# A change to a kernel

A Trainium2 kernel in Tile. Each change is traced through the code before it is run; then its result is given, and at the end why.

## The inputs

From the reference program:

~~~python
D_MODEL = 1024
BATCH = 1
SEQ = 1024
DEPTH = 1
HGRN_EXPAND = 128
HGRN_WIDTH = D_MODEL
HGRN_HEADS = HGRN_WIDTH // HGRN_EXPAND
HGRN_HEAD_V = HGRN_WIDTH // HGRN_HEADS
HGRN_CHUNK = 16
POOL_WINDOWS = (2, 4, 8, 16)
POOL_GROUPS = len(POOL_WINDOWS)
POOL_WIDTH = D_MODEL
POOL_GROUP_DIM = POOL_WIDTH // POOL_GROUPS
D_FF = 4 * D_MODEL
IN_COLS = 4 * HGRN_WIDTH + POOL_WIDTH + 2 * D_MODEL
DEEPNORM_ALPHA = (2.0 * DEPTH) ** 0.25
DEEPNORM_BETA = (8.0 * DEPTH) ** -0.25
LN_EPS = 1e-5
RMS_EPS = 1e-6
kernel_name = "hgrn2_multiscale_pool_gated_hybrid_deepnorm"
_drawn_inputs = setup_inputs
def setup_inputs(seed: int = 0) -> dict:
    key = jax.random.key(seed)
    ks = jax.random.split(key, 15)
    f32 = jnp.float32
    nrm = lambda k, s: jax.random.normal(k, s, f32)
    return {
        "x": nrm(ks[0], (BATCH, SEQ, D_MODEL)),
        "w_in": nrm(ks[1], (DEPTH, D_MODEL, IN_COLS)) * D_MODEL ** -0.5,
        "lb_logits": nrm(ks[2], (DEPTH + 1, HGRN_WIDTH)) * 0.5,
        "hgrn_norm_g": 1.0 + 0.05 * nrm(ks[3], (DEPTH, HGRN_WIDTH)),
        "w_a": nrm(ks[4], (DEPTH, HGRN_WIDTH, D_MODEL)) * HGRN_WIDTH ** -0.5,
        "w_pool": nrm(ks[5], (DEPTH, POOL_GROUPS, POOL_GROUP_DIM, POOL_GROUP_DIM)) * POOL_GROUP_DIM ** -0.5,
        "pool_scale": 1.0 + 0.05 * nrm(ks[6], (DEPTH, POOL_WIDTH)),
        "w_out": nrm(ks[7], (DEPTH, D_MODEL, D_MODEL)) * (D_MODEL ** -0.5) * DEEPNORM_BETA,
        "ln1_g": 1.0 + 0.05 * nrm(ks[8], (DEPTH, D_MODEL)),
        "ln1_b": 0.02 * nrm(ks[9], (DEPTH, D_MODEL)),
        "w_up": nrm(ks[10], (DEPTH, D_MODEL, D_FF)) * D_MODEL ** -0.5,
        "w_down": nrm(ks[11], (DEPTH, D_FF, D_MODEL)) * (D_FF ** -0.5) * DEEPNORM_BETA,
        "ln2_g": 1.0 + 0.05 * nrm(ks[12], (DEPTH, D_MODEL)),
        "ln2_b": 0.02 * nrm(ks[13], (DEPTH, D_MODEL)),
    }
def setup_inputs(seed=0):
    import zlib
    import numpy as np
    out = dict(_drawn_inputs(seed))
    spreads = {}
    factors = {'lb_logits': 6.24, 'hgrn_norm_g': 8.0, 'pool_scale': 4.593, 'ln1_b': 2.727, 'ln2_b': 2.755}
    for name, (base, spread) in spreads.items():
        noise = np.random.default_rng([zlib.crc32(name.encode()), seed]).standard_normal(out[name].shape)
        drawn = base * np.exp(spread * noise) if base else spread * noise
        out[name] = __import__('jax').numpy.asarray(drawn.astype(out[name].dtype))
    for name, factor in factors.items():
        out[name] = (out[name] * factor).astype(out[name].dtype)
    return out
~~~

## The kernel

This version passes the check below. Parts that the changes do not touch are left out, as marked.

~~~python
import math
from contextlib import ExitStack, contextmanager, nullcontext
import concourse.bass as bass
import concourse.tile as tile
from concourse import mybir
from concourse.masks import make_identity
from concourse._compat import with_exitstack
F32 = mybir.dt.float32
F32R = mybir.dt.float32r
U32 = mybir.dt.uint32
AF = mybir.ActivationFunctionType
ALU = mybir.AluOpType
# ... lines 13 to 20 left out
CH = HALF // P
# ... lines 22 to 66 left out
):
    nc = tc.nc
    V, A, G, PE = nc.vector, nc.scalar, nc.gpsimd, nc.tensor
# ... lines 70 to 76 left out
    stat = ctx.enter_context(tc.tile_pool(name="stat", bufs=1))
# ... lines 78 to 87 left out
    hg_tags = ["hg", "sc"]
    def ps_tile(tag="pj", bufs=4):
        if tag == "hg":
            hg_tags.append(hg_tags.pop(0))
            tag, bufs = hg_tags[-1], 1
        return pp.tile([P, HALF], F32, tag=tag, name=nm("ps_" + tag), bufs=bufs)
    def f(t):
        return t.bitcast(F32)
    def mm3(ps, terms):
        n = len(terms)
        for i, (wh, wl, xh, xl) in enumerate(terms):
            PE.matmul(ps, wh, xh, start=i == 0, stop=False)
            PE.matmul(ps, wh, xl, start=False, stop=False)
            PE.matmul(ps, wl, xh, start=False, stop=i == n - 1)
    def split_act(src):
        t = act_tile()
        hi, lo = t[:, 0], t[:, 1]
        A.copy(hi, src)
        V.tensor_sub(lo, src, f(hi))
        return hi, lo
    def split(src, tile_of):
        hi, lo = tile_of(), tile_of()
        A.copy(hi, src)
        V.tensor_sub(lo, src, f(hi))
        return hi, lo
    def split_into(t, src):
        hi = A.copy(t[:, 0], src)
        return V.tensor_sub(t[:, 1], src, f(t[:, 0])), hi
    ident = const.tile([P, P], F32, name="ident")
    make_identity(nc, ident)
    cmask = const.tile([P, 2, P], F32, name="cmask")
    G.memset(cmask, 1.0)
    G.affine_select(
        out=cmask[:, 0], in_=cmask[:, 0], compare_op=ALU.is_ge, fill=0.0, base=0,
        pattern=[[1, P]], channel_multiplier=-1,
    )
    for b in range(4):
        part = cmask[b * 32 : (b + 1) * 32, 1]
        G.affine_select(
            out=part, in_=part, compare_op=ALU.is_ge, fill=0.0, base=-32 * (3 - b),
            pattern=[[1, P]], channel_multiplier=-1,
        )
    eps_rms = const.tile([P, 1], F32, name="eps_rms")
    G.memset(eps_rms, RMS_EPS)
    eps_ln = const.tile([P, 1], F32, name="eps_ln")
    G.memset(eps_ln, LN_EPS)
    inv_n = const.tile([P, HALO], F32, name="inv_n")
    for i in range(HALO):
        G.memset(inv_n[:, i : i + 1], 1.0 / (i + 1))
    r = [None] * 8
    xp = {name: [None] * CH for name in ("a11", "a12", "a22", "s1", "s2", "s3", "s4")}
    made_last, made_hi, made_kp = {}, {}, {}
    @contextmanager
    def behind_parts(name):
        with tc.issue_after(made_last[name]), tc.issue_after(made_hi[name]):
            yield
    def transposed(tiles, off, kp, tag):
        ps = ps_tile(tag, 4 if tag == "pj" else 2)
        for c in range(CH):
            done = PE.transpose(ps[:, c * P : (c + 1) * P], tiles[c][:, off + kp * P : off + (kp + 1) * P], ident)
        return ps, done.ins
    def in_parts(name, kp, src):
        xp[name][kp] = act_tile()
        made_last[name], made_hi[name] = made_kp[name, kp] = [i.ins for i in split_into(xp[name][kp], src)]
    xt = [[None] * CH for _ in range(3)]
    def minus_sum(out, a, b):
        V.scalar_tensor_tensor(out, a, -1.0, b, ALU.mult, ALU.subtract)
    def first_tokens(name, *tags):
        for kp in range(CH):
            ps, _ = transposed(r[:CH], HALF if name == "a12" else 0, kp, tags[kp % len(tags)])
            in_parts(name, kp, ps)
# ... lines 159 to 165 stand in the diff
            t, x = act_tile(), xt[right][kp]
# ... lines 167 to 173 stand in the diff
        for kp in range(CH):
            if name in ("s3", "a22"):
                ps, done = transposed(r[CH:], HALF if name == "a22" else 0, kp, tags[kp % len(tags)])
                turned.append(done)
                if normal:
                    t = s[kp] if name == "s3" else half_act()
                    normed(t, ps, kp + CH * (name == "a22"))
                    ps = t
            if name == "s3":
                V.tensor_sub(s[kp], a11[kp], ps)
            elif name == "s1":
                V.tensor_add(a11[kp], s[kp], a11[kp])
            elif name == "s4":
                V.tensor_sub(a12[kp], a12[kp], s[kp])
            in_parts(name, kp, dict(s3=s, s2=s, s1=a11, s4=a12)[name][kp] if name != "a22" else ps)
            if name == "a22":
                V.tensor_sub(s[kp], ps, s[kp])
        return turned
    def prod(ps, w, name, first):
        wh, wl = w
        for k in range(CH):
            th, tl = xp[name][k][:, 0], xp[name][k][:, 1]
            with tc.high_priority(PRIO_WHOLE) if k else nullcontext():
# ... lines 197 to 203 stand in the diff
        rows_of = src[kh * HALF : (kh + 1) * HALF, :].rearrange("(k p) c -> p k c", p=P)
        done = nc.sync.dma_start(out=t, in_=rows_of[:, :, c : c + t.shape[2]])
        return t, done
    def wide_blocks(src, c1, tile_of):
        raw = [wide_block(src, kh, c1, tile_of().rearrange("p k n c -> p k (n c)"))[0] for kh in range(2)]
        return [raw[kh][:, :, n * P : (n + 1) * P] for kh in range(2) for n in range(2)]
    def loaded_blocks(src, c1, c2, done=None):
        raw = {}
        for i in ((0, 0), (1, 0), "t", (0, 1), (1, 1)):
            raw[i] = block_tile(), None
            if i != "t":
                raw[i] = wide_block(src, i[0], (c1, c2)[i[1]], raw[i][0])
        if done is not None:
            done.append(raw[1, 1][1])
        return [raw[i][0] for i in ((0, 0), (0, 1), (1, 0), (1, 1), "t")]
    def w_tile():
        return wq.tile([P, CH, P], F32R, tag="w", name=nm("w"), bufs=NW)
    hi_of, lo_of, last_act, last_add = [], [], [None], [None]
    def w_part(src):
        hi, lo = w_tile(), w_tile()
        hi_of.append(A.copy(hi, src).ins)
        lo_of.append(V.tensor_sub(lo, src, f(hi)).ins)
        return hi, lo
    @contextmanager
    def behind_weight(n=-1):
        with tc.issue_after(hi_of[n]), tc.issue_after(lo_of[n]):
            yield
    def noted(i):
        last_act[0] = i.ins
        return i
    def behind_act():
        return tc.issue_after(last_act[0])
    def behind_add():
        return tc.issue_after(last_add[0])
    n_c = [0]
    def c_wide(short=None):
        n_c[0] += short is None
        pool, n = (wq, 2) if (n_c[0] % 3 == 0 if short is None else short) else (ca, 4)
        return pool.tile([P, HALF + 2 * HALO], F32, tag="c", name=nm("c"), bufs=n)[:, : HALO + HALF]
    spare = []
    def c_tile(short=None):
        return spare.pop() if spare else c_wide(short)[:, HALO:]
    def c_soon():
        return c_tile(True)
    def c_late():
        return c_tile(False)
    def pair(raw, rooms, takes, pz_tag="pj", twin=False, pc_tag="pj", turned=False):
        b11, b12, b21, b22, t = raw if len(raw) == 5 else (*raw, None)
        c, ps = {}, {}
        def copied(room, ps):
            t = room()
            noted(A.copy(t, ps))
            return t
        def added(t, ps):
            last_add[0] = V.tensor_add(t, t, ps).ins
            return t
        def make_t3():
            c["t"] = block_tile() if t is None else t
            V.tensor_sub(c["t"], b22, b12)
        def t3():
            if twin:
                make_t3()
            return w_part(c["t"])
        def t2():
            if not twin:
                make_t3()
                make_t2()
            return w_part(b12)
        def make_t2():
            if turned:
# ... lines 274 to 276 left out
        def t4():
            if twin:
                make_t2()
            if turned:
# ... lines 281 to 284 left out
        def t1():
            if turned:
# ... lines 287 to 290 left out
        def p1(w):
            ps["a"] = ps_tile()
            prod(ps["a"], w, "a11", True)
            c[11] = copied(rooms[0], ps["a"])
        def p2(w):
            if pz_tag == "pj":
                ps["z"] = ps_tile()
            ps["c"] = ps_tile(pc_tag, 4 if pc_tag == "pj" else 2)
            prod(ps["c"], w, "a12", True)
        def p7(w):
            if pz_tag != "pj":
                ps["z"] = ps_tile(pz_tag, 2)
            prod(ps["z"], w, "s3", True)
            with tc.high_priority(PRIO):
                takes[0](added(c[11], ps["c"]))
                c[22] = copied(rooms[2], ps["z"])
        def p6(w):
            prod(ps["a"], w, "s2", False)
            with tc.high_priority(PRIO):
                c[21] = copied(rooms[1], ps["a"])
                if twin:
                    takes[2](added(c[21], ps["z"]))
        def p4(w):
            prod(ps["z"], w, "a22", False)
            if not twin:
                with tc.high_priority(PRIO):
                    takes[2](added(c[21], ps["z"]))
        def p5(w):
            prod(ps["a"], w, "s1", False)
            with tc.high_priority(PRIO):
                takes[3](added(c[22], ps["a"]))
        def p3(w):
            prod(ps["a"], w, "s4", False)
            with tc.high_priority(PRIO):
                takes[1](ps["a"])
        def t0():
            return w_part(b11)
        def b_21():
            return w_part(b21)
        def b_22():
            return w_part(b22)
        middle = (
            ((t3, p7), (t4, p4), (t2, p6), (t1, p5)) if twin else ((t2, p6), (t3, p7), (t1, p5), (t4, p4))
        )
        return tuple(
            ((operand,), ((operand, product),)) for operand, product in ((t0, p1), (b_21, p2), *middle, (b_22, p3))
        )
    turning = [iter(())]
    def run(*pairs, made=(), behind=()):
        for i, steps in enumerate(zip(*pairs)):
            made_now = list(made[i]) if made else []
            if made_now:
                made_now.pop(0)()
            with tc.issue_after(made_last[behind[i]]) if behind and behind[i] else nullcontext():
                ws = [{operand: operand() for operand in operands} for operands, _ in steps]
            for n in range(len(ws[0])):
                if made_now:
                    made_now.pop(0)()
                for w, (_, products) in zip(ws, steps):
                    operand, product = products[n]
                    product(w[operand])
                    next(turning[0], None)
    pending = []
    def finish_pending():
        while pending:
            pending.pop(0)()
    def run_ahead(steps):
        for (operand,), ((_, product),) in steps:
            w = operand()
            finish_pending()
            def product_and_turn(product=product, w=w):
                product(w)
# ... lines 363 to 376 stand in the diff
        with behind_parts("s3"):
            run(third[:1])
        run(*(p[3 : 5] for p in pairs), made=made[1:], behind=behind[1:])
        run(third[1:2])
        run(*(p[5 :] for p in pairs), made=made[3:], behind=behind[3:])
    def row_tile():
        return w_tile().rearrange("p k c -> p (k c)")
    def dram(name, width=HALF):
        return hd.tile([P, width], F32, tag=name, name=name)
    vd = [[dram(f"v{u}_{nh}", CH * HALF) for nh in range(2)] for u in range(2)]
    ca = ctx.enter_context(tc.tile_pool(name="ca", bufs=4, reuse_waits="tile"))
    wq = w_scope.enter_context(tc.tile_pool(name="wq", bufs=1, side="right", reuse_waits="tile"))
    with tc.tile_pool(name="xr", bufs=8, side="right", reuse_waits="tile") as xr:
        prm_r = xr.tile([48, P], F32, tag="prm", name="prm_r", bufs=1)
        nc.scalar.dma_start(out=prm_r[0:16, :], in_=lb_logits.rearrange("l (j p) -> (l j) p", p=P))
        nc.scalar.dma_start(out=prm_r[16:24, :], in_=hgrn_norm_g[0].rearrange("(j p) -> j p", p=P))
        nc.scalar.dma_start(out=prm_r[24:32, :], in_=pool_scale[0].rearrange("(j p) -> j p", p=P))
        nc.scalar.dma_start(out=prm_r[32:40, :], in_=ln1_g[0].rearrange("(j p) -> j p", p=P))
        nc.scalar.dma_start(out=prm_r[40:48, :], in_=ln1_b[0].rearrange("(j p) -> j p", p=P))
        prm = const.tile([P, 64], F32, name="prm")
        ps = ps_tile("hg", 2)
        def idle_products(n):
            for _ in range(n):
                done = PE.matmul(ps[:, P : 2 * P], ident, ident, start=True, stop=True)
            return done.ins
        g_col, pscale = prm[:, 16:24], prm[:, 24:32]
        gain_of, bias_of = ([prm[:, n + k : n + k + 1] for k in range(KT)] for n in (32, 40))
        lb = const.tile([P, 8], F32, name="lb")
        one_lb = const.tile([P, 8], F32, name="one_lb")
        e01 = const.tile([P, 16], F32, name="e01")
        x_rows = [xr.tile([P, CH, D], F32, name=f"x{u}", bufs=1) for u in range(2)]
        for t in range(8):
            r[t] = x_rows[t // CH][:, t % CH]
        xt[:] = (
            [xr.tile([P, HALF], F32, name=f"xt{i}", bufs=1) for i in range(CH)],
            [r[c][:, :HALF] for c in range(CH)], [r[c][:, HALF:] for c in range(CH)],
        )
        def load_x(u, w):
            rows_of = x2[u * HALF : (u + 1) * HALF, w].rearrange("(t p) c -> p t c", p=P)
            return nc.sync.dma_start(out=x_rows[u][:, :, w], in_=rows_of)
        def act_rows():
            return [f(act_tile()) for _ in range(2)]
        def wide_rows():
            return [xr.tile([P, CH, HALF], F32, tag="b", name=nm("b"), bufs=1)]
        def raw_tile_rows():
            return [block_tile((1, HALF)) for _ in range(4)]
        def load_block(tiles, kh, nh, ks=None):
            n = CH // len(tiles)
            for i, t in enumerate(tiles):
                k0, k1 = ks or (i * n, i * n + n)
                rows_of = w_in[kh * HALF + k0 * P : kh * HALF + k1 * P, 2 * D + nh * HALF : 2 * D + (nh + 1) * HALF]
                nc.sync.dma_start(out=t[:, k0:k1] if ks else t, in_=rows_of.rearrange("(k p) c -> p k c", p=P))
        def rows_of_block(tiles):
            return [t[:, k] for t in tiles for k in range(CH // len(tiles))]
        blocks = b11, b22, b21, b12 = wide_rows(), raw_tile_rows(), act_rows(), act_rows()
        for k0, k1 in ((0, 1), (1, 2), (2, 4)):
            load_x(0, slice(k0 * P, k1 * P))
            load_block(b11, 0, 0, (k0, k1))
        load_x(0, slice(HALF, D))
        load_block(b21, 1, 0)
        load_x(1, slice(0, HALF))
        load_block(b22, 1, 1)
        load_block(b12, 0, 1)
        last_x = load_x(1, slice(HALF, D))
        b11, b22, b21, b12 = (rows_of_block(t) for t in blocks)
        def parts(rows):
            return [split(row, row_tile) for row in rows]
        def three(ps, w, name, k, c, first):
            t = slice(c * P, (c + 1) * P)
            th, tl = xp[name][k][:, 0, t], xp[name][k][:, 1, t]
            PE.matmul(ps, th, w[k][0], start=first, stop=False, skip_group_check=True)
            PE.matmul(ps, th, w[k][1], start=False, stop=False, skip_group_check=True)
            PE.matmul(ps, tl, w[k][0], start=False, stop=k == CH - 1, skip_group_check=True)
# ... lines 450 to 457 left out
        def by_rows(w, name, take):
            for c in range(CH):
                ps = ps_tile("hg", 2)
# ... lines 461 to 481 left out
        def take_p4(c, ps):
            c21[c] = r[CH + c][:, HALF:]
            taken["a22", c] = V.tensor_add(c21[c], c22[c], ps).ins
        def take_p6(c, ps):
            made_last["p6"] = taken["s2", c] = V.tensor_add(c21[c], c21[c], ps).ins
# ... lines 487 to 495 left out
        def first_turned(kp, tag):
            banks[kp], done = transposed(r[:CH], 0, kp, tag)
            in_parts("a11", kp, banks[kp])
            return done
        def row_parts(kp, behind):
            lo_done, hi_done = made_kp["a11", behind]
            with tc.issue_after(lo_done), tc.issue_after(hi_done):
                w.extend(parts([b11[kp]]))
        def first_products(k, cs):
            th, tl = xp["a11"][k][:, 0], xp["a11"][k][:, 1]
            for t, wk in ((th, w[k][0]), (th, w[k][1]), (tl, w[k][0])):
                for c in cs:
                    done = PE.matmul(
                        chain[c], t[:, c * P : (c + 1) * P], wk, start=k == 0 and t is th and wk is w[k][0],
                        stop=k == CH - 1 and t is tl, skip_group_check=True,
                    )
            return done.ins
# ... lines 513 to 516 left out
        turned = first_turned(0, "tr")
        with tc.issue_after(turned):
            done = idle_products(IDLE_PRODUCTS[1])
        with tc.issue_after(done):
            done = first_products(0, (0, 1))
        with tc.issue_after(done):
            first_turned(1, "tr")
            row_parts(1, 0)
            first_products(0, (2, 3))
            done = PE.transpose(ps[:, 0:48], prm_r, ident[0:48, 0:48]).ins
        V.tensor_copy(prm[:, 0:48], ps[:, 0:48])
        with tc.issue_after(done):
            done = first_products(1, (0, 1))
        with tc.issue_after(done):
            first_turned(2, "hg")
            row_parts(2, 2)
            first_turned(3, "hg")
# ... lines 534 to 538 left out
        with behind_parts("a11"):
# ... lines 540 to 546 left out
            V.tensor_scalar(one_lb, lb, -1.0, 1.0, ALU.mult, ALU.add)
# ... lines 548 to 550 left out
        with tc.issue_after(done):
            first_tokens("a12", "tr")
# ... lines 553 to 556 left out
        with behind_parts("a11"):
            w = parts(b21)
        second_tokens("s3", "tr")
# ... lines 560 to 564 left out
        second_tokens("a22", "tr")
        c22_rooms = iter(r[CH:])
        by_rows(w, "s3", copied(c22, lambda: next(c22_rooms)[:, :HALF]))
        with behind_parts("s3"):
# ... lines 569 to 572 left out
        second_tokens("s2")
# ... lines 574 to 576 left out
        with tc.issue_after(taken["a22", 1]):
            second_tokens("s1")
        onto_chain(w, "s2", False, take_p6)
        with tc.issue_after(taken["a22", 1]):
# ... lines 581 to 587 left out
        with tc.issue_after(taken["s2", 1]):
            second_tokens("s4")
        onto_chain(w, "s1", False, take_p5)
        with behind_parts("s1"):
            w = parts(b22)
        onto_chain(w, "s4", False, take_p3)
# ... lines 594 to 599 left out
    osd = {name: [dram(f"{name}_{kp}") for kp in range(CH)] for name in ("s1", "s2", "s3", "s4")}
# ... lines 601 to 605 left out
        raw = [block_tile((HALF,)) for _ in range(2)]
# ... lines 607 to 614 left out
    def o_operand(name, queue=None):
        where = dict(a11=lambda kp: od[kp][0], a12=lambda kp: od[kp + CH][0], a22=lambda kp: od[kp + CH][1])
        for kp in range(CH):
# ... lines 618 to 621 left out
            if queue is None:
                last_load[0] = load.ins
            split_into(xp[name][kp], t)
    FIRST = {(0, 0): ("s3", "s2", "s4"), (0, 1): ("s1",), (1, 0): (), (1, 1): ()}
    ONTO = {(0, 0): (), (0, 1): ("s3", "s2", "s4"), (1, 0): ("s4",), (1, 1): ("s2", "s1", "s4")}
# ... lines 627 to 637 left out
    with tc.tile_pool(name="tmp", bufs=1, side="right", reuse_waits="tile") as tmp:
# ... lines 639 to 651 left out
        def small(tag, shape, bufs=2):
# ... lines 653 to 655 left out
        def head_inputs(h, behind=()):
# ... lines 657 to 666 left out
            def take_q(u):
                def take(src):
                    t = qs[u] = tt("q")
                    noted(A.activation(t, src, AF.Sigmoid))
                    V.scalar_tensor_tensor(t, src, QSCALE, t, ALU.mult, ALU.mult)
                return take
            with tc.issue_after(last_x.ins) if not h else nullcontext():
# ... lines 674 to 680 left out
            else:
                run(steps, behind=behind)
# ... lines 683 to 711 left out
        held, pool_parts = [None, None], []
        def pool_products():
# ... lines 714 to 727 left out
            def parts(g, u, raw, pods):
                with behind_weight():
# ... lines 730 to 732 left out
                    for t in pods:
                        hi, lo = row_tile(), row_tile()
                        pool_parts[:] = A.copy(hi, t).ins, V.tensor_sub(lo, t, f(hi)).ins
# ... lines 736 to 742 left out
            for n, (g, u) in enumerate(todo):
                if n + 2 < len(todo):
                    soon.append(load(*todo[n + 2]))
                wh, wl = w_parts[g]
                for i in (0, 1) if g < CH - 1 else (1, 0):
# ... lines 748 to 753 left out
                    ps = ps_tile("tr", 2)
                    mm3(ps, [(wh[:, c, w], wl[:, c, w], *pl[c]) for c in range(2)])
# ... lines 756 to 758 left out
                    else:
                        V.scalar_tensor_tensor(t, ps, pscale[:, j : j + 1], t, ALU.mult, ALU.mult)
# ... lines 761 to 770 left out
        def pooled(g):
            j, win = 2 * g, WINDOWS[g]
            def mean(c, u):
                for lo in (QUARTER, 0):
# ... lines 775 to 786 left out
                    V.scalar_tensor_tensor(pv[:, n:], cur[:, n:], 1.0 / win, pv[:, n:], ALU.mult, ALU.subtract)
# ... lines 788 to 833 left out
        class Half:
            def __init__(self, h, u, before):
                self.h, self.u, self.before = h, u, before
            def prepare(self):
# ... lines 838 to 840 left out
                for i in range(2):
                    w = slice(i * QUARTER, (i + 1) * QUARTER)
                    V.tensor_tensor_scan(fd[:, w], first_of, ft[:, w], 1.0, ALU.max, ALU.mult)
# ... lines 844 to 846 left out
                V.tensor_tensor_scan(
                    to_end[:, HALF - 2 : QUARTER - 1 : -1], ft[:, HALF - 1 : QUARTER : -1], first_of[:, 1:],
                    1.0, ALU.mult, ALU.max,
                )
                V.tensor_tensor_scan(
                    to_end[:, QUARTER - 1 :: -1], ft[:, QUARTER : 0 : -1], first_of, 0.0, ALU.mult, ALU.max,
# ... lines 853 to 914 left out
            def turn_keys(self):
                n = CH - self.u
                pt = ps_tile("tr", 2)
                for c in range(n):
                    PE.transpose(pt[:, chunk(c)], self.ke[:, chunk(c)], ident)
                self.ket = tt("tH")
                A.copy(self.ket[:, : n * P], pt[:, : n * P])
            def scores(self):
                def score(part, lo, keys, queries):
                    PE.matmul(sc[part : part + 32, lo : lo + queries.shape[-1]], keys, queries, start=True, stop=True)
# ... lines 925 to 949 left out
            def states(self):
                n = CH - self.u
                ds = ps_tile("hg", 2)
                for c in range(n):
                    PE.matmul(ds[:, chunk(c)], self.ket[:, chunk(c)], self.v[:, c], start=True, stop=True)
                self.st = tt("st")
                for c in range(n):
# ... lines 957 to 959 left out
                    else:
                        V.scalar_tensor_tensor(o, prev, self.dec[:, c : c + 1], ds[:, chunk(c)], ALU.mult, ALU.add)
            def load(self):
                self.v = values(self.h, self.u)
            def outputs(self):
                self.og = loaded(ogd[self.h][self.u], lambda: tt("og"))
                o = ps_tile("hg", 2)
                for c in range(CH):
                    w, prev = chunk(c), self.prev(c)
                    PE.matmul(o[:, w], att[:, c], self.v[:, c], start=True, stop=prev is None)
                    if prev is not None:
                        PE.matmul(o[:, w], self.qi[:, w], prev, start=False, stop=True)
# ... lines 972 to 983 left out
            def turn_outputs(self):
                pt = ps_tile("tr", 2)
                for c in range(CH):
                    PE.transpose(pt[:, chunk(c)], self.on[:, chunk(c)], ident)
                gain = (g_neg if self.u else g_col)[:, self.h : self.h + 1]
                V.scalar_tensor_tensor(self.og, pt, gain, self.og, ALU.mult, ALU.mult)
# ... lines 990 to 1042 left out
        with tc.manual_schedule(engines={mybir.EngineType.PE}):
# ... lines 1044 to 1071 left out
        def gated(j, u, park):
            def take(src):
                with tc.issue_after(last_load[0]):
# ... lines 1075 to 1080 left out
            return mg.tile([P, CH, 2, P], F32, tag="raw", name=nm("raw"), bufs=3)
        def a_pair(p):
            cols = 2 * p * P, (2 * p + 1) * P
            raw = loaded_blocks(w_a, *cols) if p in (0, 3) else wide_blocks(w_a, cols[0], mg_raw)
            if p == 1:
                raw[0], _ = wide_block(w_a, 0, cols[0], block_tile())
            room = mg_tile("room", 6)
            takes = [gated(2 * p + i, u, p < 2) for u in range(2) for i in range(2)]
            return pair(raw, (room, room, room), takes, "hg", True, turned=True)
        def split_tokens(srcs):
            return [split_act(t) for t in srcs]
        def split_rows(srcs, tile_of):
            made = []
            for src in srcs:
                t, (hi, lo) = c_tile(), tile_of()
                nc.gpsimd.dma_start(out=t, in_=src)
                A.copy(hi, t)
                V.tensor_sub(lo, t, f(hi))
                made.append((hi, lo))
            return made
        def act_parts():
            t = act_tile()
            return t[:, 0], t[:, 1]
        def tokens(u, kh):
            return merged[u][kh * CH : kh * CH + CH]
        out_ops = {}
        def split_a11():
            out_ops["p1"] = [split_tokens(tokens(0, 0))]
        def make_s3():
            for k in range(CH):
                V.tensor_sub(merged[1][k], merged[0][k], merged[1][k])
        def split_b11():
            out_ops["p1"].append(split_rows(out_rows_of(0, 0), act_parts))
        def split_b21():
            out_ops["p2"] = [split_rows(out_rows_of(1, 0), act_parts)]
        names = ("a11", "a12", "s3", "a22", "s2", "s1", "s4", None)
        two = [a_pair(p) for p in range(2)]
        def step(i):
            if i == 0:
                with behind_weight(-3):
                    o_operand(names[1], nc.gpsimd)
            elif names[i + 1]:
                o_operand(names[i + 1])
            run(*(p[i : i + 1] for p in two))
        with tc.issue_after(pool_parts[0]), tc.issue_after(pool_parts[1]):
            o_operand("a11", nc.gpsimd)
        for i in range(2):
            step(i)
    pk_scope = ExitStack()
    pk.append(pk_scope.enter_context(tc.tile_pool(name="pk", bufs=1, side="right", reuse_waits="tile")))
    for i in range(2, 7):
        step(i)
    two = [a_pair(p) for p in range(2, 4)]
    then = split_a11, make_s3, split_b11, split_b21, lambda: None, lambda: None, lambda: None
    for i, after in enumerate(then):
        run(*(p[i : i + 1] for p in two))
        after()
    mg_scope.close()
    rows = rows_scope.enter_context(tc.tile_pool(name="rows", bufs=8, reuse_waits="tile"))
    def ln_params(tile_of, *srcs):
        out = []
        for src in srcs:
            out.append(tile_of())
            nc.scalar.dma_start(out=out[-1], in_=src.to_broadcast([P, D]))
        return out
    NP = FF // P // 2
    hid = [[hd.tile([P, HALF], F32, tag=f"h{i}_{s}", name=f"h{i}_{s}") for s in range(7)] for i in range(NP)]
# ... lines 1148 to 1153 stand in the diff
        for c in range(CH):
            t = u * CH + c
            if r[t] is None:
                r[t] = rows.tile([P, D], F32, tag="rows", name=nm("r"))
                if u:
                    parts_of_row[t] = stat.tile([P, 2, 6], F32, tag="lst", name=nm("lst"), bufs=CH)
                else:
                    sums[t] = stat.tile([P, 4], F32, tag="sums", name=nm("sums"), bufs=CH)
                nc.sync.dma_start(out=r[t], in_=x2[t * P : (t + 1) * P, :])
            ps, w = chains[chain][c], slice(c * P, (c + 1) * P)
            for k, ((xh, xl), (wh, wl)) in enumerate(zip(xs, ws)):
                PE.matmul(ps, xh[:, w], wh, start=fresh and k == 0, stop=False, skip_group_check=True)
                PE.matmul(ps, xh[:, w], wl, start=False, stop=False, skip_group_check=True)
                PE.matmul(ps, xl[:, w], wh, start=False, stop=k == CH - 1, skip_group_check=True)
            y = r[t][:, nh * HALF : (nh + 1) * HALF]
            scale = 1.0 if (t, nh) in begun else ALPHA
            begun.add((t, nh))
            with tc.high_priority(PRIO):
                if whole and u:
                    V.scalar_tensor_tensor(y, y, scale, ps, ALU.mult, ALU.add)
                    with tc.high_priority(PRIO_NORM):
                        V.bn_stats(parts_of_row[t][:, nh], y)
                elif whole:
                    V.scalar_tensor_tensor(y, y, scale, ps, ALU.mult, ALU.add, accum_out=sums[t][:, nh : nh + 1])
                else:
                    V.scalar_tensor_tensor(y, y, scale, ps, ALU.mult, ALU.add)
            if then:
                with tc.high_priority(PRIO_NORM):
                    then(t)
    def norm_row(t):
        y, mv = r[t], sums[t] if t < CH else stat.tile([P, 4], F32, tag="lmv", name=nm("lmv"), bufs=4)
        if t < CH:
            V.tensor_scalar(mv[:, 2:3], mv[:, 0:1], mv[:, 1:2], -1.0 / D, ALU.add, ALU.mult)
            A.activation(junk, y, AF.Square, bias=mv[:, 2:3], accum_out=mv[:, 3:4])
            A.activation(mv[:, 3:4], mv[:, 3:4], AF.Sqrt, bias=eps_ln, scale=1.0 / D)
            V.reciprocal(mv[:, 3:4], mv[:, 3:4])
            V.tensor_mul(mv[:, 2:3], mv[:, 2:3], mv[:, 3:4])
        else:
# ... lines 1192 to 1198 stand in the diff
            nc.sync.dma_start(out=nd[t][:, w], in_=y[:, w])
    def row_parts():
        return row_tile(), row_tile()
    r = [None] * 8
    s2 = [half_act() for _ in range(CH)]
    for k in range(CH):
        V.tensor_sub(s2[k], merged[1][CH + k], merged[1][k])
    out_product("p1", 1, True, 0, 0, False)
    out_ops["p2"].insert(0, split_tokens(tokens(0, 1)))
    out_ops["p6"] = split_tokens(s2), split_rows(out_td["t2"], row_parts)
    out_product("p2", 0, True, 0, 0, True)
    for k in range(CH):
        V.tensor_add(merged[0][k], s2[k], merged[0][k])
    out_ops["p5"] = split_tokens(tokens(0, 0)), split_rows(out_td["t1"], act_parts)
    out_product("p6", 1, False, 1, 0, False)
    for k in range(CH):
        V.tensor_sub(merged[0][CH + k], merged[0][CH + k], s2[k])
    out_ops["p3"] = split_tokens(tokens(0, 1)), split_rows(out_rows_of(1, 1), row_parts)
    out_product("p5", 1, False, 1, 1, False)
    out_ops["p7"] = split_tokens(tokens(1, 0)), split_rows(out_td["t3"], act_parts)
    out_product("p3", 1, False, 0, 1, True, norm_row)
    out_ops["p4"] = split_tokens(tokens(1, 1)), split_rows(out_td["t4"], act_parts)
    out_product("p7", 0, True, 1, 1, True)
# ... lines 1222 to 1228 stand in the diff
        rows_of = w_down[b * M * 2 * P : (b + 1) * M * 2 * P, :].rearrange("(n s p) c -> s p n c", s=2, p=P)
        def load(s, n, behind):
            with tc.issue_after(behind.ins):
                nc.sync.dma_start(out=out[s][:, n : n + 2], in_=rows_of[s][:, n : n + 2])
        return [lambda behind, s=s, n=n: load(s, n, behind) for s in range(2) for n in range(0, M, 2)]
    with tc.tile_pool(name="up", bufs=1, side="right", reuse_waits="tile") as up:
        n_c[0] = 0
        def c_wide(short=None):
            n_c[0] += 1
            pool, n = ((ca, 4), (up, 4), (ca, 4), (up, 4), (wq, 2))[n_c[0] % 5]
            return pool.tile([P, HALF + 2 * HALO], F32, tag="c", name=nm("c"), bufs=n)[:, : HALO + HALF]
        def up_raw_tile():
            return up.tile([P, CH, 2, P], F32, tag="raw", name=nm("raw"), bufs=2)
        def relu2(t, src):
            A.activation(t, src, AF.Relu)
            A.activation(t, t, AF.Square)
            return t
        def units(i, raw):
            h = [None] * 4
            def put(slot, t):
                nc.sync.dma_start(out=hid[i][slot], in_=t)
            def take(n):
                def take(src):
                    h[n] = relu2(c_tile() if n == 1 else src, src)
                return take
            def last(src):
                take(1)(src)
                h11, h12, h21, h22 = h
                s1 = c_tile()
                V.tensor_add(s1, h21, h22)
                put(4, s1)
                put(3, h22)
                V.tensor_sub(h21, h11, h21)
                put(5, h21)
                put(0, h11)
                s2 = c_tile()
                V.tensor_sub(s2, s1, h11)
                put(2, s2)
                s4 = c_tile()
                V.tensor_sub(s4, h12, s2)
                put(1, h12)
                put(6, s4)
            return pair(raw, (c_tile,) * 3, (take(0), last, take(2), take(3)), "hg", i < 2, "tr" if i == 2 else "pj")
        blocks = loaded_blocks(w_up, 0, P), wide_blocks(w_up, 2 * P, up_raw_tile)
        pairs = [units(i, raw) for i, raw in enumerate(blocks)]
# ... lines 1274 to 1280 stand in the diff
            nc.sync.dma_start(out=raw[2 * kh + n], in_=rows_of)
        third = units(2, raw)
        with tc.issue_after(turned[3]):
            run(pairs[1][:1])
        run_second(pairs, third)
        spare[:] = [*xt[2], *(r[t][:, HALF:] for t in range(CH, 8))]
        run(third[2:])
        spare.clear()
        rows_scope.close()
        res_scope = ExitStack()
        res = res_scope.enter_context(tc.tile_pool(name="res", bufs=1, reuse_waits="tile"))
        g1, b1 = ln_params(lambda: res.tile([P, D], F32, tag="ln", name=nm("ln"), bufs=2), ln1_g, ln1_b)
        def residual_row(t):
            y = res.tile([P, D], F32, tag="y", name=nm("y"), bufs=3)
            nc.gpsimd.dma_start(out=y, in_=nd[t])
            for i in range(2):
                w = slice(i * HALF, (i + 1) * HALF)
                V.tensor_mul(y[:, w], y[:, w], g1[:, w])
                V.tensor_add(y[:, w], y[:, w], b1[:, w])
            nc.gpsimd.dma_start(out=xd[t], in_=y)
        for i in range(3, NP):
            done = []
            raw = loaded_blocks(w_up, i * 2 * P, i * 2 * P + P, done)
            if i == NP - 2:
                res_scope.close()
                fw = ctx.enter_context(tc.tile_pool(name="fw", bufs=1, reuse_waits="tile"))
                ws0 = [fw.tile([P, M, D], F32, tag="draw", name=nm("draw"), bufs=2) for _ in range(2)]
            if i == NP - 2:
                for part in down_rows(0, ws0):
                    part(done[0])
            run(units(i, raw))
            if 0 <= i - 5 < 8:
                residual_row(i - 5)
        def high_low(tile_of):
            return tile_of(), tile_of()
        hf = [f(act_tile()) for _ in range(2)]
        dh = [high_low(act_tile) for _ in range(4)]
        dw = [high_low(act_tile) for _ in range(4)]
        t1, t2 = f(act_tile()), [f(act_tile()) for _ in range(2)]
        touched, h_load = set(), []
        def turn(ring):
            ring.append(ring.pop(0))
            return ring[-1]
        def add_to(t, n, ps):
            y = r[t][:, n * HALF : (n + 1) * HALF]
            if (t, n) not in touched:
                V.scalar_tensor_tensor(y, y, ALPHA, ps, ALU.mult, ALU.add)
                touched.add((t, n))
            else:
                V.tensor_add(y, y, ps)
        def quarters(ws, g):
            return [ws[s][:, g * 2 : g * 2 + 2, n * HALF : (n + 1) * HALF] for s in range(2) for n in range(2)]
        def parts(hi, lo, src):
            A.copy(hi, src)
            V.tensor_sub(lo, src, f(hi))
            return hi, lo
        steps = (
            ("p1", 0, 1, True, (0, 0)), ("p7", 5, 0, True, (1, 1)), ("p6", 2, 1, False, (1, 0)),
            ("p4", 3, 0, False, (1, 0)), ("p5", 4, 1, False, (1, 1)), ("p3", 6, 1, False, (0, 1)),
            ("p2", 1, 0, True, (0, 0)),
        )
        NBLK = NP // M
        banks = [[ps_tile() for _ in range(CH)], [ps_tile(tag, 2) for tag in ("hg", "hg", "tr", "tr")]]
        ws = ws0
        def down_operands(b, name, slot):
            ops = []
            for g in range(2):
                h, (hh, hl), (wh, wl) = turn(hf), turn(dh), turn(dw)
# ... lines 1349 to 1360 left out
                ops.append((*parts(hh, hl, h), *parts(wh, wl, src)))
            return ops
        def down_tile(ops, chain, fresh, c):
            ps = banks[1 - chain][c]
            w = slice(c * P, (c + 1) * P)
            for n in range(M):
                hh, hl, wh, wl = (t[:, n % 2] for t in ops[n // 2])
                PE.matmul(ps, hh[:, w], wh, start=fresh and n == 0, stop=False, skip_group_check=True)
                PE.matmul(ps, hh[:, w], wl, start=False, stop=False, skip_group_check=True)
                PE.matmul(ps, hl[:, w], wh, start=False, stop=n == M - 1, skip_group_check=True)
# ... lines 1371 to 1377 left out
        name, slot, chain, fresh, (u, nh) = steps[0]
# ... lines 1379 to 1382 left out
        for c, ps in done:
            add_to(c, nh, ps)
    def last_norm(t):
        mv = stat.tile([P, 4], F32, tag="lmv", name=nm("lmv"), bufs=4)
        junk = dr.tile([P, D], F32, tag="junk", name=nm("junk"))
        A.activation(junk, r[t], AF.Copy, accum_out=mv[:, 3:4])
        A.activation(mv[:, 0:1], mv[:, 3:4], AF.Copy, scale=-1.0 / D)
        A.activation(junk, r[t], AF.Square, bias=mv[:, 0:1], accum_out=mv[:, 1:2])
        A.activation(mv[:, 2:3], mv[:, 1:2], AF.Sqrt, bias=eps_ln, scale=1.0 / D)
        V.scalar_tensor_tensor(r[t], r[t], mv[:, 0:1], g2, ALU.add, ALU.mult)
        V.reciprocal(mv[:, 2:3], mv[:, 2:3])
        V.scalar_tensor_tensor(r[t], r[t], mv[:, 2:3], b2, ALU.mult, ALU.add)
        nc.sync.dma_start(out=out2[t * P : (t + 1) * P, :], in_=r[t])
    def end_norm(t, mv, z, *parts):
        y, junk = r[t], dr.tile([P, D], F32, tag="junk", name=nm("junk"))
        V.tensor_scalar(mv[:, 2:3], mv[:, 0:1], mv[:, 1:2], -1.0 / D, ALU.add, ALU.mult)
        A.activation(junk, y, AF.Square, bias=mv[:, 2:3], accum_out=mv[:, 3:4])
        A.activation(mv[:, 3:4], mv[:, 3:4], AF.Sqrt, bias=eps_ln, scale=1.0 / D)
        V.scalar_tensor_tensor(z, y, mv[:, 2:3], g2, ALU.add, ALU.mult)
        V.reciprocal(mv[:, 3:4], mv[:, 3:4])
        for w, eng in zip(parts, (nc.sync, nc.scalar, nc.sync)):
            V.scalar_tensor_tensor(z[:, w], z[:, w], mv[:, 3:4], b2[:, w], ALU.mult, ALU.add)
# ... lines 1405 to 1417 left out
        for i, (name, slot, chain, fresh, (u, nh)) in enumerate(steps):
# ... lines 1419 to 1441 left out
    for i, c in ((0, 0), (0, 1), (1, 0), (1, 1), (0, 2), (1, 2), (0, 3), (1, 3)):
        _, _, chain, fresh, (_, nh) = ends[i]
        ps = down_tile(ops[i], chain, fresh, c)
        with tc.high_priority(PRIO) if c == CH - 1 else nullcontext():
            y = r[c][:, nh * HALF : (nh + 1) * HALF]
            V.scalar_tensor_tensor(y, y, 1.0, ps, ALU.mult, ALU.add, accum_out=sums[c][:, i : i + 1])
# ... lines 1448 to 1474 left out
~~~

## The check

Each version is built for the chip and then run in the instruction-level simulator with its race detector on. The run must end, and the outputs must be finite and agree with the reference within bounds. A version can fail by a data race, a semaphore race, a deadlock, NaN or inf, wrong values, a read of memory that it has not written, or a refusal by the build. The simulator fills memory that was never written with NaN and refuses most reads of bytes that still belong to an earlier tile. Tile gives a tile its slot at its first write; tiles of one tag take their slots in the order in which the code first writes them, while other ready work may be reordered; a deadlock over slots is found when the kernel is built.

## Change 1, to the kernel above

~~~diff
--- before.py
+++ after.py
@@ -159,7 +159,7 @@
             A.copy(xt[name == "a12"][kp], ps)
     def normed(out, ps, col):
         return A.activation(out, ps, AF.Identity, bias=bias_of[col], scale=gain_of[col])
-    def first_normed(name, *tags):
+    def first_normed(name, *tags, behind=None):
         right = name == "a12"
         for kp in range(CH):
             ps, _ = transposed(r[:CH], HALF * right, kp, tags[kp % len(tags)])
@@ -167,7 +167,8 @@
             xp[name][kp] = t
             made_hi[name] = normed(t[:, 0], ps, CH * right + kp).ins
             V.tensor_scalar(x, ps, gain_of[CH * right + kp], bias_of[CH * right + kp], ALU.mult, ALU.add)
-            made_last[name] = V.tensor_sub(t[:, 1], x, f(t[:, 0])).ins
+            with tc.issue_after(behind) if behind else nullcontext():
+                made_last[name] = V.tensor_sub(t[:, 1], x, f(t[:, 0])).ins
     def second_tokens(name, *tags, normal=False):
         a11, a12, s = xt
         turned = []
@@ -197,7 +198,10 @@
                 PE.matmul(ps, wh[:, k], th, start=first and k == 0, stop=False, skip_group_check=True)
             with tc.high_priority(PRIO_WHOLE):
                 PE.matmul(ps, wh[:, k], tl, start=False, stop=False, skip_group_check=True)
-                PE.matmul(ps, wl[:, k], th, start=False, stop=k == CH - 1, skip_group_check=True)
+                last_product[0] = PE.matmul(
+                    ps, wl[:, k], th, start=False, stop=k == CH - 1, skip_group_check=True
+                ).ins
+    last_product = [None]
     def block_tile(shape=(CH, P)):
         return wq.tile([P, *shape], F32, tag="raw", name=nm("raw"), bufs=6)
     def wide_block(src, kh, c, t):
@@ -363,14 +367,14 @@
                 next(turning[0], None)
             pending.append(product_and_turn)
     def run_second(pairs, third):
-        def later(name, tag=None, after=None):
+        def later(name, tag=None, after=None, added=False):
             def made():
-                with tc.issue_after(made_last[after]) if after else nullcontext():
+                with tc.issue_after(last_add[0] if added else made_last[after]) if after else nullcontext():
                     second_tokens(name, tag, normal=True)
             return made
         made = (
             (lambda: None, later("a22", "tr")), (later("s2", after="s3"),), (later("s1", after="s2"),),
-            (later("s4", after="s1"),), (),
+            (lambda: None, later("s4", after="s1", added=True)), (),
         )
         behind = (None, "s3", None, None, None)
         run(*(p[2 : 3] for p in pairs), made=made, behind=behind)
@@ -1148,6 +1152,7 @@
     nd, xd = ([hd.tile([P, D], F32, tag=f"{n}{t}", name=f"{n}{t}") for t in range(8)] for n in ("n", "x"))
     junk = f(act_tile()).rearrange("p a b -> p (a b)")
     chains = [[ps_tile(tag, 2) for tag in ("hg", "hg", "tr", "tr")], [ps_tile() for _ in range(CH)]]
+    scaled = [None]
     begun, sums, parts_of_row = set(), [None] * 8, {}
     def out_product(name, chain, fresh, u, nh, whole, then=None):
         xs, ws = out_ops[name]
@@ -1192,7 +1197,7 @@
             V.bn_aggr(mv[:, 0:2], parts_of_row[t])
             A.activation(mv[:, 3:4], mv[:, 1:2], AF.Sqrt, bias=eps_ln)
             V.reciprocal(mv[:, 3:4], mv[:, 3:4])
-            V.tensor_scalar(mv[:, 2:3], mv[:, 0:1], mv[:, 3:4], -1.0, ALU.mult, ALU.mult)
+            scaled[0] = V.tensor_scalar(mv[:, 2:3], mv[:, 0:1], mv[:, 3:4], -1.0, ALU.mult, ALU.mult).ins
         for i in range(2 if t == 7 else 1):
             w = slice(i * HALF, (i + 1) * HALF) if t == 7 else slice(0, D)
             A.activation(y[:, w], y[:, w], AF.Identity, bias=mv[:, 2:3], scale=mv[:, 3:4])
@@ -1222,7 +1227,7 @@
     xt[:] = [r[c][:, HALF:] for c in range(CH)], [c_tile() for _ in range(CH)], [r[c][:, :HALF] for c in range(CH)]
     first_normed("a12", "pj")
     out_product("p4", 0, False, 1, 0, True, norm_row)
-    first_normed("a11", "pj")
+    first_normed("a11", "pj", behind=scaled[0])
     pk_scope.close()
     M = 4
     def down_rows(b, out):
@@ -1274,7 +1279,8 @@
         run(pairs[0][1:2])
         run(pairs[1][1:2])
         run(pairs[0][:1])
-        turned = second_tokens("s3", "tr", "hg", normal=True)
+        with tc.issue_after(last_product[0]):
+            turned = second_tokens("s3", "tr", "hg", normal=True)
         raw = [r[CH + n][:, :HALF].rearrange("p (k c) -> p k c", c=P) for n in range(4)]
         for kh, n in ((0, 0), (1, 0), (1, 1), (0, 1)):
             rows_of = w_up[kh * HALF : (kh + 1) * HALF, (4 + n) * P : (5 + n) * P].rearrange("(k p) c -> p k c", p=P)
~~~

### Trace

1. The hunks in order.
   - `first_normed` gains `behind=None`; the `V.tensor_sub(t[:, 1], x, f(t[:, 0]))` goes inside `tc.issue_after(behind)` when `behind` is set. It touches act tiles and `xt`.
   - `prod` stores the last matmul's instruction in `last_product[0]`; `last_product = [None]` is defined after `prod`.
   - `later` gains `added`; with it the edge comes from `last_add[0]`. The `made` entry for "s4" becomes `(lambda: None, later("s4", after="s1", added=True))`.
   - `scaled = [None]` is added near `out_product`; `norm_row` stores its `V.tensor_scalar` for rows 4 to 7.
   - `first_normed("a11", "pj", behind=scaled[0])`.
   - `second_tokens("s3", "tr", "hg", normal=True)` is wrapped in `tc.issue_after(last_product[0])`.
   No shape, tag, bank or pool changes.

2. Names. `last_product` is assigned in the enclosing kernel function after `def prod`, and `prod` is a closure that looks the name up when called. Is `prod` called before the assignment? The definitions `block_tile`, `wide_block`, `pair` and `run` follow, and the first calls come later through `run`. `last_product[0] = ...` is item assignment, so no local is created. `scaled[0] = ...` in `norm_row` is item assignment too, and `scaled` is defined before the first `out_product`. Both names resolve.

3. Is `scaled[0]` set at `first_normed("a11", "pj", behind=scaled[0])`? The argument is evaluated after `out_product("p4", 0, False, 1, 0, True, norm_row)`. There u=1, so t = 4..7, and `then(t)` runs `norm_row(t)` for each. For t >= CH (CH = 512/128 = 4) the else branch stores the instruction. `scaled[0]` is therefore the scale instruction of row 7. The earlier call `out_product("p3", ..., 0, 1, True, norm_row)` has u=0, rows 0..3, and does not set it. The value is not None, and `.ins` is what the other edges pass.

4. Does the edge in `first_normed` close a cycle? The edge runs from row 7's V.tensor_scalar to each V.tensor_sub (four of them). Row 7's scaling depends on `bn_stats`, `bn_aggr`, Sqrt and reciprocal, which depend on the p4 products into `chains[0]`, operands `out_ops["p4"]`, and r[7]. Do any of these depend on the a11 lo parts? The a11 act tiles come after p4 in code order. The slot of a new act tile is waited for from older tiles, among them p4's and p7's operands; these are released by p4's and p7's matmuls, which precede row 7's statistics. So the waits point the same way as the edge.
   PSUM: `transposed(..., "pj")` uses 4 banks. Each transposed bank is read by A `normed` and V `tensor_scalar`, neither of them inside the edge. So banks are freed without the held sub. Does the pj ring wait on anything of p4? Chain 0 is hg, hg, tr, tr; chain 1 is the pj set, finished by p3. Nothing of p4 waits on pj for a11.

5. Vector order. In `first_normed` the loop traces tensor_scalar(kp), then sub(kp). The four x tiles are `xt[0]` for a11 (`right` is 0): `r[c][:, HALF:]`, overwritten after the a12 transposes read those halves. The held subs come after row 7's scaling, which is traced earlier on V. All edges go from an earlier traced instruction to a later one, so the traced order itself satisfies every edge. Does priority reorder V so that a slot wait conflicts? Row 7's chain runs under PRIO_NORM and waits for no V work of a11. `lmv` has bufs=4 and rows 4..7 take four slots. The question closes.

6. `made_last["a11"]` still holds the sub, the last one traced. `x` and `t[:, 0]` are read in the sub; their writers are tensor_scalar and normed just above. Data dependencies are Tile's, and a NoSync edge only adds order on an engine.

7. The edge on `second_tokens("s3")`. Per the Tile semantics, `issue_after(ins)` adds edges to instructions on `ins`'s engine, here the PE. So the PE transposes of `r[CH:]` come after the last product traced. Just before it is `run(pairs[0][:1])`; the steps listed are `pairs[0][1:2]`, `pairs[1][1:2]`, `pairs[0][:1]`. `last_product[0]` is thus the last matmul of pair 0's p1 (t0), with k=3, start False.
   Does that product need anything from s3? p1 uses `xp["a11"]` and `ps["a"]`, pj. Pair 0's p2 took pj (`pc_tag` is "pj" for units 0 and 1); `pz_tag` is "hg", so `ps["z"]` is not allocated until p7. PSUM use: pair 0 c, pair 1 c, pair 0 a, each pj: three of four. The a11 transposes used pj earlier and their banks are freed by their readers. No wait on tr or hg leads back to p1.

8. The a12 products likewise: p2 of pair 0 and pair 1 use b_21 weights and `xp["a12"]`. Weight slots (`w`, NW) for t0 are released by earlier products, which precede.
   Are the s3 act tiles in the way? Seven names times 4 tiles take act slots; p1's parts are already made. After the s3 block, `turned[3]` serves `run(pairs[1][:1])`, which follows s3 transposes; pair 1's p1 comes after pair 0's p1. No cycle. `turned` is still bound inside the with, so `tc.issue_after(turned[3])` reads it.

9. What of the banks s3 takes? tags "tr", "hg": the "hg" goes through `hg_tags` rotation with bufs=1 tags, while "tr" takes 2. The chains' banks are freed by V reads in p4. The counts are as before, and the rotation is the same because no `ps_tile` call was added.

10. `run_second`. `made[3]` is consumed by `run(*(p[5:] ...), made=made[3:])`. In `run`, for i=0 `made_now = [lambda, later(s4)]`; with `made_now.pop(0)()` first the no-op runs, then operands are made, then n=0 pops `later("s4")`, then the products. Each step has one product, so `len(ws[0])` is 1 and both entries are called. Previously s4 was made before the operands; now it comes between operands and products. Index 5 is the sixth step; non-twin: p1, p2, p6, p7, p5, p4, p3. For units `twin` is the `turned` position: `pair(raw, rooms, takes, "hg", i < 2, ...)`, so twin is true for i=0,1: p1, p2, p7, p4, p6, p5, p3. Index 5 is p5 (s1) and index 6 is p3 (s4). s4 is needed at index 6.

11. Does s4 destroy what p5 needs? s4 does `V.tensor_sub(a12[kp], a12[kp], s[kp])` on `xt`, then in_parts; p5 reads `xp["s1"]`, made at index 4 (`made[2]`). s4 reads s (s2) and a12; neither changes at p5. `xp["s4"]` is complete before p3.

12. Is `last_add[0]` set, and on which side? p7 calls `added(c[11], ps["c"])`, p6 with twin calls `added(c[21], ps["z"])`. Index 4 is p6, traced before; so `last_add[0]` is pair 1's V.tensor_add in p6. But `run(third[1:2])` comes between: third's p2 makes no add. The edge therefore binds s4's V subs after p6's add. That add needs `ps["z"]` (p4) and c[21] from A.copy of the p6 product: no s4. Does p6 or its c room need a slot that s4 frees? `c_tile` slots come from ca, up and wq, released by hid stores and takes, not by s4.
   The former `made_last["s1"]` edge is gone: `in_parts("s1")` reads a11, which s4 never writes, so no hazard hung on it. Any true overlap is Tile's to sync.

13. Act slots: s4's four act tiles need older act tiles freed. Their number is in the omitted lines, but s4's tiles follow s1's in first-write order as before. What s4 waits for must be older act tiles. If the ring forced s4 to wait for s1's release by p5, moving after p5's operands changes nothing, since both old and new order trace s4 before p5's product. Weight slots: the t1 operands are now first written before s4; they are freed by earlier products.

14. Forecast: the edits add order-only edges, each from an instruction traced earlier to a later one, and no buffer or index changes. The riskiest is the sub held behind row 7's scaling, closed by p4's `norm_row` being traced fully before and needing nothing of a11. A slot deadlock in unprinted pool sizes is the remaining possibility. A pass is expected.

Verdict before the run: it passes the check (chance of passing: 88 in 100).

### Result

The version deadlocked.

~~~text
DeadlockException: Deadlock detected!
Tile c_1739_9199 (needed by I-9200, InstTensorCopy from kernel.py::259) is waiting for a slot of tag 'c' of pool 'wq' (bufs=2); all of that tag's slots are held by c_1668_8817, c_1671_8820.
Tile c_1761_9321 (needed by I-9322, InstTensorCopy from kernel.py::259) is waiting for a slot of tag 'c' of pool 'ca' (bufs=4); all of that tag's slots are held by c_1669_8818, c_1670_8819, c_1720_9110, c_1743_9218.
Tile raw_1829_9745 (needed by I-9746, InstDMACopy from kernel.py::209) is waiting for a slot of tag 'raw' of pool 'wq' (bufs=6); all of that tag's slots are held by raw_1799_9583, raw_1800_9585, raw_1801_9587, raw_1802_9588, raw_1803_9590, raw_1828_9743.
Tile w_1804_9592 (needed by I-9594, InstTensorCopy from kernel.py::228) is waiting for a slot of tag 'w' of pool 'wq' (bufs=10); all of that tag's slots are held by w_1750_9240, w_1751_9241, w_1767_9349, w_1768_9350, w_1773_9399, w_1774_9400, w_1775_9403, w_1776_9404, w_1795_9546, w_1796_9547.
If the tiles on a line above must be live at the same time, raise bufs= for their tag or give some of them another tag.
  line 1476, in kernel: with _tile.TileContext(nc, **_TC) as tc:
~~~

## Trying a fix

The held `c_1668` to `c_1671` are the four `c_tile()` buffers of `xt[1]`, the `a12` tokens: two in `wq`, two in `ca`. "s4" still reads and rewrites them, so they stay held until it has run. Counting the new `c_wide` rotation, `c_1739` is pair 1's `c[22]` of `p7`, and `c_1761` is its `c[21]` of `p6`; `c_1720` and `c_1743` are the first products' rooms of pair 1 and `third`. `added=True` puts the s4 subtractions behind `last_add[0]`, pair 1's add onto `c_1761`. That copy needs a `ca` slot which s4 must free: a cycle. The `w` and `raw` lines likely follow from it. s4 must be free to run before both copies. Naming s1 again supplies that in one line and keeps s4 traced after the operands.

~~~diff
--- before.py
+++ after.py
@@ -375,5 +375,5 @@
         made = (
             (lambda: None, later("a22", "tr")), (later("s2", after="s3"),), (later("s1", after="s2"),),
-            (lambda: None, later("s4", after="s1", added=True)), (),
+            (lambda: None, later("s4", after="s1")), (),
         )
         behind = (None, "s3", None, None, None)
~~~

With the edge from s1's last part, s4 waits for no room of `p7` or `p6`, as in the passing kernel, so it can release all four `xt[1]` tiles. The new place of s4 behind the operands adds no edge to them, and the order of `act_tile` first writes should stay. The edges on the a11 low parts and the s3 transposes remain. A second cycle through them, or through unprinted slot counts, is the remaining risk; it looks small. Chance of passing: 88 in 100.

The patched version passed the check.

The run confirms that s4 held behind `last_add[0]` made the deadlock: one changed line removed it from the build, and the version then passed in the simulator; nothing was run on a chip. It does not prove any other hunk by itself. The patch cures the fault and gives up holding s4 behind `p6`'s add. The new place of s4 stays; the `added` parameter and its branch are now unused.

## Why change 1 failed

An order-only edge may not start at an instruction that waits, directly or through anything it depends on, for a slot that cannot come free before the held instructions have run. Tile's rule that a tile takes its slot at its first write makes that wait real, though the source is traced earlier. Before the change the edge came from `made_last["s1"]`, the split of the s1 tokens, which writes no `c` room.

On a chip. The build stops while the instructions are being ordered, so no program exists and nothing reaches a chip.

The trace in hindsight. Step 12 went wrong. It named the right edge source, pair 1's add in p6, and asked the right question. It then closed it with "`c_tile` slots come from ca, up and wq, released by hid stores and takes, not by s4".

That assumed every `c` tile belongs to the units. The line `xt[:] = [r[c][:, HALF:] for c in range(CH)], [c_tile() for _ in range(CH)], ...` stands in the diff's context, and `a11, a12, s = xt` makes its four `c` tiles `a12`. Following requests through `n_c[0] % 5` shows which pool each room of the units asks. The `a12` tiles themselves come from the earlier `c_wide`, whose count at that point rests on left-out lines; the message shows that two of them are in `wq` and two in `ca`. Step 12's "no s4" about what the add needs is false for the same reason.

The add's other input closes a cycle as well. Pair 1's p4 accumulates onto `ps["z"]` and must wait for the copy out of it into `c[22]`, whose `wq` slot is held by an a12 tile.

Step 14 repeated the error: edges from earlier traced to later instructions were taken as safe, though an earlier instruction can wait for a slot that the later one frees. It also placed any remaining slot risk in unprinted sizes, whereas the `c` sizes are printed in `c_wide`.

Step 10 misnames an argument: `i < 2` is the fifth positional argument of `pair`, which is `twin`, and `turned` keeps its default. The order of products it derives is right, and its reordering of s4 after the operands remains in the patched version.

To carry over. When an order-only edge is added or its source moved, check whether the source instruction, or anything it depends on, needs a slot that cannot come free until the held instructions have run; trace order alone does not rule out that cycle.
